# A change to a kernel

A Trainium2 kernel in raw Bass. Each change is traced through the code before it is run; then its result is given, and at the end why.

## The inputs

From the reference program:

~~~python
D_MODEL = 1024
BATCH = 1
SEQ = 512
DEPTH = 1
DEC_BATCH = 8
DEC_SEQ = 16
PAST_LEN = 1024
CHUNK = 64
GLA_BLOCK = 16
EPS = 1e-6
SSD_HEADS = 16
SSD_HEAD_DIM = 64
SSD_INNER = SSD_HEADS * SSD_HEAD_DIM
SSD_GROUPS = 2
SSD_STATE = 128
SSD_CONV = 4
SSD_CONV_DIM = SSD_INNER + 2 * SSD_GROUPS * SSD_STATE
GLA_HEADS = 4
GLA_DK = 128
GLA_DV = 256
GLA_RANK = 16
GLA_TAU = 16.0
ML_HEADS = 4
ML_DK = 256
ML_DV = 256
ML_INNER = ML_HEADS * ML_DV
FFN_HIDDEN = -(-8 * D_MODEL // (3 * 256)) * 256
IN_SPLITS = (SSD_INNER, SSD_CONV_DIM, SSD_HEADS,
             GLA_HEADS * GLA_DK, GLA_HEADS * GLA_DK, GLA_HEADS * GLA_DV,
             GLA_HEADS * GLA_DV, GLA_RANK,
             ML_HEADS * ML_DK, ML_HEADS * ML_DK, ML_INNER,
             ML_HEADS, ML_HEADS, ML_INNER,
             3 * D_MODEL)
IN_DIM = sum(IN_SPLITS)
kernel_name = 'gated_parallel_ssd_gla_mlstm_stream_step'
~~~

The reference program's inputs, by name, type and shape:

~~~text
x_prompt: float32 [1, 512, 1024]
x_sample: float32 [8, 16, 1024]
c_prompt: float32 [1, 1024]
c_sample: float32 [8, 1024]
state_ssd_conv: float32 [1, 8, 3, 1536]
state_ssd: float32 [1, 8, 16, 64, 128]
state_gla: float32 [1, 8, 4, 128, 256]
state_mlstm_c: float32 [1, 8, 4, 256, 256]
state_mlstm_n: float32 [1, 8, 4, 256]
state_mlstm_m: float32 [1, 8, 4]
w_ada: float32 [1, 1024, 6144]
b_ada: float32 [1, 6144]
g_pre_mix: float32 [1, 1024]
g_post_mix: float32 [1, 1024]
g_pre_ffn: float32 [1, 1024]
g_post_ffn: float32 [1, 1024]
w_in: float32 [1, 1024, 12840]
ssd_conv_w: float32 [1, 4, 1536]
ssd_conv_b: float32 [1, 1536]
ssd_dt_bias: float32 [1, 16]
ssd_a_log: float32 [1, 16]
ssd_d: float32 [1, 16]
ssd_norm: float32 [1, 1024]
gla_w_gate: float32 [1, 16, 512]
gla_b_gate: float32 [1, 512]
gla_norm: float32 [1, 1024]
ml_b_i: float32 [1, 4]
ml_b_f: float32 [1, 4]
ml_b_o: float32 [1, 1024]
ml_norm: float32 [1, 1024]
b_branch: float32 [1, 3072]
w_br_ssd: float32 [1, 1024, 1024]
w_br_gla: float32 [1, 1024, 1024]
w_br_ml: float32 [1, 1024, 1024]
w_out: float32 [1, 1024, 1024]
w_ffn_gate: float32 [1, 1024, 2816]
w_ffn_up: float32 [1, 1024, 2816]
w_ffn_down: float32 [1, 2816, 1024]
~~~

## The kernel

This version passes the check below. Parts that the changes do not touch are left out, as marked.

~~~python
from contextlib import ExitStack
import numpy as np
import concourse.bass as bass
from concourse import mybir
F32 = mybir.dt.float32
F32R = mybir.dt.float32r
BF16 = mybir.dt.bfloat16
ALU = mybir.AluOpType
ACT = mybir.ActivationFunctionType
AX = mybir.AxisListType.X
P = 128
D = 1024
KT = D // P
SEQ, DEC_B, DEC_S = 512, 8, 16
T = SEQ + DEC_B * DEC_S
NT = T // P
NPT = SEQ // P
HALF = T // 2
# ... lines 19 to 35 left out
CONST_W = [("ident", P), ("ones", P)]
# ... lines 37 to 47 left out
MASKS = ["ident", "negstp", "negtsp", "negsts", "negtss"]
def constant_table():
    t = {}
    i = np.arange(P)
    t["ident"] = np.eye(P)
# ... lines 53 to 68 left out
    return np.concatenate([np.asarray(t[n], np.float32) for n in [n for n, _ in CONST_W] + MASKS[1:]], axis=1)
class Ctx:
# ... lines 71 to 82 left out
    def clear(self):
        rest = [sem for sem in self.sems.values() if all(sem is not other for other in self.done)]
        with self.nc.Block() as block:
            @block.gpsimd
            def _(pool):
# ... lines 88 to 90 left out
            def _(dve):
# ... lines 92 to 94 left out
            def _(act):
# ... lines 96 to 122 left out
        if self.shared is None or name in self.single:
# ... lines 124 to 151 left out
class Projection:
# ... lines 153 to 155 left out
    def __init__(self, nc, m, chunks, order, pt, pm, gt):
# ... lines 157 to 162 left out
        self.acc = m.ps("acc", [P, 2, 512])
        self.tm_out = m.sb("tm_out", [P, self.RING, CW])
        self.cm_out = m.sb("cm_out", [P, self.RING, HALF])
# ... lines 166 to 174 left out
    def tabulate(self):
# ... lines 176 to 193 left out
        self.splits, self.loads = [[] for _ in range(U)], [[] for _ in range(U)]
# ... lines 195 to 254 left out
        before = [k for k in range(n) if self.slot[k] == s]
# ... lines 256 to 264 left out
    def split_hi(self, act, n, q):
        if self.chunks[n].how in ("wino", "down"):
            return self.block_hi(act, n, q)
        raw, hi, _ = self.buffers(n)
# ... lines 269 to 313 left out
    def unit_out(self, n, x):
        return self.out(self.first[n] + x)[:, 0:HALF]
    def multiply(self, pe, u):
# ... lines 317 to 328 left out
        if c.how == "wino":
            return self.ffn.multiply_quarter(pe, n, x, self.out(u)[:, 0:HALF], self.acc_full)
# ... lines 331 to 337 left out
        if c.kind == "CM":
            half, j = (x // 2, x % 2) if c.how == "up" else (x % 2, x // 2)
            tok, col = slice(half * HALF, (half + 1) * HALF), slice(j * P, (j + 1) * P)
            out = self.out(u)[:, 0:HALF]
# ... lines 342 to 362 left out
    def act_unit(self, act, u):
# ... lines 364 to 374 left out
        acc, read = self.out(u), self.read[self.bank[u]]
        if c.how in self.CM:
# ... lines 377 to 379 left out
            if c.how == "copy_cm":
                nc.scalar.activation(out, acc[:, 0:HALF], ACT.Copy).then_inc(read, 1)
            else:
                b = c.dst // P + x // 2
                nc.scalar.activation(out, acc[:, 0:HALF], ACT.Tanh, bias=self.br_bias[:, b:b + 1], scale=0.5
# ... lines 385 to 393 left out
        elif c.how == "small":
            act.wait_ge(self.acc_full, u + 1)
            nc.scalar.activation(self.small_cm[:, x * HALF:(x + 1) * HALF], acc[0:SMALL, 0:HALF], ACT.Copy
# ... lines 397 to 403 left out
        elif c.how == "wino":
            self.ffn.act_quarter(act, u, n, x, acc[:, 0:HALF], read)
        elif c.how == "up" and x % 2 == 0:
            act.wait_ge(self.acc_full, u + 1)
            self.ffn.gate(act, self.nth[u] // 2, acc[:, 0:HALF], read)
# ... lines 409 to 421 left out
    def act_store(self, act, u):
        n, x = self.units[u]
        c, r = self.chunks[n], self.ring[u]
        if c.how in self.CM:
# ... lines 426 to 428 left out
            act.dma_start(dst[row:row + P, (x % 2) * HALF:(x % 2 + 1) * HALF], self.cm_out[:, r % self.RING, :]
# ... lines 430 to 436 left out
    def dve_unit(self, dve, u):
# ... lines 438 to 442 left out
        acc, read = self.out(u), self.read[self.bank[u]]
# ... lines 444 to 455 left out
        elif c.how == "merge":
            dve.wait_ge(self.acc_full, u + 1)
            self.merge.add(dve, self.nth[u], acc[:, 0:HALF], read)
        elif c.how == "up" and x % 2 == 1:
            dve.wait_ge(self.acc_full, u + 1)
            self.ffn.up(dve, self.nth[u] // 2, acc[:, 0:HALF], read)
        elif c.how == "wino":
            self.dve_late(dve, u - 1)
            self.dve_last(dve, u - 2)
            self.ffn.dve_quarter(dve, u, n, x, acc[:, 0:HALF], read)
# ... lines 466 to 516 left out
class Head(Stage):
    ORDER = [(0, k) for k in range(KT)] + [(2, 0)] + [(1, k) for k in range(KT)]
    def __init__(self, nc, m, consts, mx, proj, conv, acts, c_t, table, masks, table_src, c_all, x_rows, w_ada, b_ada,
                 mods, negs, x, xt):
        self.nc, self.m, self.mx, self.ident, self.proj, self.conv = nc, m, mx, consts("ident"), proj, conv
# ... lines 522 to 555 left out
    def act_start(self, act):
# ... lines 557 to 573 left out
        for part, k in self.ORDER:
# ... lines 575 to 577 left out
            else:
                at = (slice(None), k, slice(0, HALF) if part == 0 else slice(HALF, SEQ))
                last = nc.scalar.activation(self.hi[at], self.xt[at], ACT.Identity, bias=self.mods[:, 0, k, 0:1],
                                            scale=self.mods[:, 1, k, 0:1])
            last.then_inc(E("hi"), 1)
            if (part, k) in ((0, KT - 1), (1, 2)):
                self.proj.take_early(act, 1 if part else 0)
        self.end(act)
    def pool_start(self, pool):
        E, nc, stat = self.m.sem, self.nc, self.stat
        nc.gpsimd.memset(self.power[:], -0.5)
        pool.drain()
        for t in range(NT):
            pool.wait_ge(E("squared"), t + 1)
            nc.gpsimd.tensor_scalar(stat[:, t, 1:2], stat[:, t, 0:1], 1.0 / D, EPS, ALU.mult, ALU.add)
            pool.drain()
            nc.gpsimd.tensor_tensor(stat[:, t, 2:3], stat[:, t, 1:2], self.power[:], ALU.pow).then_inc(E("rstd"), 1)
        self.end(pool)
    def dve_start(self, dve):
        E, nc = self.m.sem, self.nc
        nc.vector.memset(self.c_t[:], 0.0)
        dve.drain()
        dve.wait_ge(E("ct_tr"), 1)
        nc.vector.tensor_copy(self.c_t[:, :, 0:NSTREAM], self.ct_ps).then_inc(E("c_t"), 1)
        for t in range(NT):
            dve.wait_ge(E("rstd"), t + 1)
            nc.vector.tensor_scalar(self.x[:, t], self.x[:, t], self.stat[:, t, 2:3], None, ALU.mult).then_inc(E("xs"), 1)
        self.conv.dve_cols(dve)
        self.proj.warm_lo(dve)
        dve.wait_ge(E("b_in"), 16 * QUADS)
        dve.wait_ge(E("product"), 1)
        nc.vector.tensor_tensor(self.rows[:], self.proj.acc[:, 1], self.bias[:], ALU.add).then_inc(E("rows"), 1)
        dve.wait_ge(E("cols_tr"), 1)
        for j in range(QUADS):
            part, k = j // 2, slice(4 * (j % 2), 4 * (j % 2) + 4)
            cols = self.mx[:, j, 0:4 * 32].rearrange("p (k s) -> p k s", k=4)[:, :, 0:NSTREAM]
            if part == 0:
                nc.vector.tensor_copy(self.mods[:, 0, k], cols)
            else:
                nc.vector.scalar_tensor_tensor(self.mods[:, 1, k], cols, 1.0, over(self.conv.pre_cols[:, k], 2, NSTREAM),
                                               ALU.add, ALU.mult)
        dve.drain().then_inc(E("cols"), 1)
        own = self.xt[:, :, SEQ:T].rearrange("p k (b s) -> p k b s", b=DEC_B)
        wide = lambda part: self.mods[:, part, :, 1:NSTREAM].unsqueeze(3).to_broadcast([P, KT, DEC_B, DEC_S])
        for n, (part, k) in enumerate(self.ORDER):
            if part == 2:
                nc.vector.tensor_tensor(own, own, wide(1), ALU.mult)
                dve.drain()
                nc.vector.tensor_tensor(own, own, wide(0), ALU.add).then_inc(E("moved"), 1)
            dve.wait_ge(E("hi"), n + 1)
            if part == 2:
                at = (slice(None), slice(None), slice(SEQ, T))
            else:
                at = (slice(None), k, slice(0, HALF) if part == 0 else slice(HALF, SEQ))
                nc.vector.tensor_scalar(self.xt[at], self.xt[at], self.mods[:, 1, k, 0:1], self.mods[:, 0, k, 0:1],
                                        ALU.mult, ALU.add)
                dve.drain()
            nc.vector.tensor_tensor(self.lo[at], self.xt[at], self.hi[at].bitcast(F32), ALU.subtract).then_inc(E("lo"), 1)
        self.conv.dve_start(dve)
        self.end(dve)
        dve.wait_ge(E("table_in"), 32)
        nc.vector.tensor_copy(self.masks[:, 0, :], self.ident)
        nc.vector.tensor_copy(self.masks[:, 1:, :], self.negs)
    @property
    def ct_ps(self):
        return self.proj.acc[:, 0, 0:KT * NSTREAM].rearrange("p (k s) -> p k s", k=KT)
    def pe_start(self, pe):
        E, nc = self.m.sem, self.nc
        pe.wait_ge(E("silu"), 1)
        pe.wait_ge(E("ident_in"), 16)
        for k in range(KT):
            last = nc.tensor.transpose(self.ct_ps[:, k, :], self.c_silu[:, k * P:(k + 1) * P],
                                       self.ident[0:NSTREAM, 0:NSTREAM])
        last.then_inc(E("ct_tr"), 1)
        for t in range(NT):
            pe.wait_ge(E("xs"), t + 1)
            for q in range(2):
                if t >= 2:
                    pe.wait_ge(E("turned"), 2 * (t - 2) + q + 1)
                for k in range(4):
                    last = nc.tensor.transpose(self.mx[:, 2 * (t % 2) + q, k * P:(k + 1) * P],
                                               self.x[:, t, (4 * q + k) * P:(4 * q + k + 1) * P], self.ident)
                last.then_inc(E("tr"), 1)
# ... lines 661 to 669 stand in the diff
            rows = slice(32 * j, 32 * j + 32)
            for k in range(4):
# ... lines 672 to 678 stand in the diff
        elif u == 2:
            pe.wait_ge(self.m.sem("lo"), KT + 1 + k + 1)
class Convolution(Stage):
    NC = XBC // P
    NH = DEC_B * HIST
    NR = NH + 5
    STEPS = [("conv", c) for c in range(XBC // P + 2)]
    def __init__(self, nc, m, consts, mx, keep, br_rows, sources, outs, early_rows, keep_cols):
        self.nc, self.m, self.ident, self.mx = nc, m, consts("ident"), mx
        self.sources, self.outs, self.br_rows = sources, outs, br_rows
        self.x_tm, self.b_tm, self.bc_cm, self.br_bias, self.norm_cols, self.g_cols, self.pre_cols = keep
        NC, NH, NR = self.NC, self.NH, self.NR
        self.rows, self.bias_rows = early_rows[0:NR, 0:XBC], early_rows[0:8 * KT, XBC:XBC + P]
        self.cols = keep_cols
        self.raw_p = m.sb("raw_p", [P, 2, HIST + SEQ])
        self.raw_s = m.sb("raw_s", [P, 2, DEC_B, HIST + DEC_S])
        self.sums = m.sb("sums", [P, 2, T])
        self.conv = m.sb("conv", [P, 2, T])
        self.tail = m.sb("tail", [P, 2, HIST + NH])
        self.tail_rows = m.sb("tail_rows", [HIST + NH, NC, P])
        self.flat = mx[:].rearrange("p b n -> p (b n)")
        E = m.sem
        self.rows_in, self.cols_tr, self.cols_ready = E("rows_in"), E("cols_tr"), E("cols_ready")
        self.summed, self.silu_done, self.tok_tr, self.tok_read = E("summed"), E("silu_done"), E("tok_tr"), E("tok_read")
        self.tail_read, self.taken, self.out_stored = E("tail_read"), E("taken"), E("out_stored")
    def bank(self, c):
        return 1 + 2 * (c % 2)
    def sp_start(self, sp):
        NH = self.NH
        for r0, r1, src in ((0, NH, 0), (NH, NH + 4, 1), (NH + 4, self.NR, 2)):
            sp.dma_start(self.rows[r0:r1, :], self.sources[src]).then_inc(self.rows_in, 16)
        r = 0
        for src in self.br_rows:
            n = src.shape[0] // P
            sp.dma_start(self.bias_rows[r:r + n, :], src.rearrange("(c p) -> c p", p=P)).then_inc(self.rows_in, 16)
            r += n
    def pe_start(self, pe):
        pe.wait_ge(self.rows_in, 16 * (3 + len(self.br_rows)))
        for c in range(self.NC):
            self.nc.tensor.transpose(self.mx[:, 5, c * self.NR:(c + 1) * self.NR],
                                     self.rows[:, c * P:(c + 1) * P], self.ident[0:self.NR, 0:self.NR])
        self.nc.tensor.transpose(self.mx[:, 5, 384:384 + 8 * KT], self.bias_rows, self.ident[0:8 * KT, 0:8 * KT]
                                 ).then_inc(self.cols_tr, 1)
    def dve_start(self, dve):
        self.nc.vector.memset(self.raw_p[:, :, 0:HIST], 0.0)
        dve.drain()
    def dve_cols(self, dve):
        nc = self.nc
        dve.wait_ge(self.cols_tr, 1)
        nc.vector.tensor_scalar(self.br_bias[:], self.mx[:, 5, 384:384 + 3 * KT], 0.5, None, ALU.mult)
        nc.vector.tensor_copy(self.norm_cols[:], self.mx[:, 5, 384 + 3 * KT:384 + 6 * KT])
        nc.vector.tensor_copy(self.g_cols[:], self.mx[:, 5, 384 + 6 * KT:384 + 7 * KT])
        nc.vector.tensor_copy(self.pre_cols[:], self.mx[:, 5, 384 + 7 * KT:384 + 8 * KT])
        nc.vector.tensor_copy(self.cols[:], self.mx[:, 5, 0:self.NC * self.NR].rearrange(
            "p (c r) -> p c r", c=self.NC)).then_inc(self.cols_ready, 1)
        dve.wait_ge(self.cols_ready, 1)
    def take(self, act, c, half, acc, read):
        nc, s = self.nc, c % 2
        if half == 0:
            if c >= 2:
                act.wait_ge(self.summed, c - 1)
            nc.scalar.activation(self.raw_p[:, s, HIST:HIST + HALF], acc[:, 0:HALF], ACT.Copy).then_inc(read, 1)
            return
        cut = SEQ - HALF
        nc.scalar.activation(self.raw_p[:, s, HIST + HALF:], acc[:, 0:cut], ACT.Copy)
        nc.scalar.activation(self.raw_s[:, s, :, HIST:], acc[:, cut:HALF].rearrange("p (b t) -> p b t", b=DEC_B),
                             ACT.Copy).then_inc(read, 1)
        act.drain().then_inc(self.taken, 1)
    def dve(self, dve, step):
        _, c = step
        if c >= self.NC:
            return
        nc, NH, NR, s = self.nc, self.NH, self.NR, c % 2
        raw_p, raw_s, sums, tail = self.raw_p, self.raw_s, self.sums, self.tail
        col = self.cols[:, c, :]
        nc.vector.tensor_copy(raw_s[:, s, :, 0:HIST], col[:, 0:NH].rearrange("p (b r) -> p b r", b=DEC_B))
        dve.drain()
        dve.wait_ge(self.taken, c + 1)
        if c >= 2:
            dve.wait_ge(self.silu_done, c - 1)
# ... lines 759 to 790 left out
    def pe(self, pe, step):
# ... lines 792 to 799 left out
        if c < KT + 2:
            for t in range(NT):
                nc.tensor.transpose(self.flat[:, at + t * P:at + (t + 1) * P],
                                    self.result(c)[:, t * P:(t + 1) * P], self.ident)
        pe.wait_ge(self.summed, c + 1)
        nc.tensor.transpose(self.flat[0:HIST + self.NH, at + T:at + T + P], self.tail[:, c % 2, :], self.ident
# ... lines 806 to 818 left out
class Ssd(Stage):
# ... lines 820 to 877 left out
    def sp(self, sp, step):
# ... lines 879 to 889 left out
        elif kind == "b":
            _, i, g = step
# ... lines 892 to 930 left out
    def act(self, act, step):
# ... lines 932 to 952 left out
        elif kind in ("a", "b"):
            _, i, g = step
# ... lines 955 to 1033 left out
    def dve(self, dve, step):
# ... lines 1035 to 1074 left out
        elif kind == "a":
            _, i, g = step
# ... lines 1077 to 1089 left out
        elif kind == "b":
            _, i, g = step
# ... lines 1092 to 1154 left out
    def pe_dmat(self, pe, i, g, half):
# ... lines 1156 to 1161 left out
        nc.tensor.matmul(out, self.masks("ident"), over(self.masks("negst" + late), 1, 4), start=True, stop=False)
# ... lines 1163 to 1180 left out
    def pe(self, pe, step):
# ... lines 1182 to 1200 left out
        elif kind == "a":
            _, i, g = step
# ... lines 1203 to 1223 left out
        elif kind == "b":
            _, i, g = step
# ... lines 1226 to 1236 left out
        elif kind == "turn":
            pe.wait_ge(E("state"), 2 * self.LAST)
            pe.wait_ge(E("dexp"), 4 * NT)
            for k in range(8):
                last = nc.tensor.transpose(mx[:, 1 + k // 4, (k % 4) * P:(k % 4 + 1) * P],
                                           self.state[:, k * P:(k + 1) * P], self.consts("ident"))
            last.then_inc(E("p_tr"), 1)
        elif kind == "s0":
# ... lines 1245 to 1249 left out
            for c, b in enumerate(self.STREAM_BANKS):
                if it:
                    pe.wait_ge(E("s_new"), 4 * (it - 1) + c + 1)
                for j in range(4):
                    last = nc.tensor.transpose(mx[:, b, j * P:(j + 1) * P], self.s_in[it % 2][:, c, j, :],
                                               self.consts("ident"))
# ... lines 1256 to 1276 left out
class Gla(Stage):
# ... lines 1278 to 1513 left out
    def dve(self, dve, step):
# ... lines 1515 to 1529 left out
        elif kind == "tile":
            for i, t in self.active(step):
                n = self.NL[i]
                if t == 0:
# ... lines 1534 to 1536 left out
                    nc.vector.tensor_tensor(self.att[:, i % 2], self.heads(self.mx[:, 0, :]),
                                            over(self.consts("ident"), 1, H), ALU.mult).then_inc(E("diag_read"), 1)
# ... lines 1539 to 1603 left out
    def pe_tile(self, pe, i, t):
        E, nc, n, H = self.m.sem, self.nc, self.NL[i], self.H
        qk, v, ident = self.qk[:, i % 2], self.v[:, i % 2], self.consts("ident")
# ... lines 1607 to 1631 left out
        if t == n + 3:
# ... lines 1633 to 1637 left out
            for h in range(H):
                last = nc.tensor.transpose(self.mx[:, 1, h * P:(h + 1) * P], self.kt[:, h, :], ident)
# ... lines 1640 to 1661 left out
class Mlstm(Stage):
# ... lines 1663 to 1792 left out
    def act(self, act, step):
# ... lines 1794 to 1825 left out
        elif kind == "head" and step[2] < H:
            _, i, h = step
# ... lines 1828 to 1897 left out
    def dve(self, dve, step):
# ... lines 1899 to 1952 left out
        elif kind == "head":
            _, i, h = step
# ... lines 1955 to 2012 left out
    def row_matrix(self, i, mask, k):
        out, late = self.mx[:, 1, :], "s" if i == self.LAST else "p"
        self.nc.tensor.matmul(out, self.masks("ident"), over(self.masks(mask + late), 1, self.H), start=True, stop=False)
        for h in range(self.H):
            last = self.nc.tensor.matmul(out[:, h * P:(h + 1) * P], over(k[:, h], 1, P), self.consts("ident"),
                                         start=False, stop=(h == self.H - 1))
        return last
    def pe(self, pe, step):
        E, nc, kind, H, mx = self.m.sem, self.nc, step[0], self.H, self.mx
        ident = self.consts("ident")
# ... lines 2023 to 2050 left out
        elif kind == "wts":
# ... lines 2052 to 2054 left out
            for b in range(2):
                for j in range(4 * b, 4 * b + 4):
                    last = nc.tensor.transpose(mx[:, 3 + b, (j % 4) * P:(j % 4 + 1) * P], self.qk[:, i % 2, 1, j, :],
                                               ident)
# ... lines 2059 to 2063 left out
        elif kind == "head":
            _, i, h = step
# ... lines 2066 to 2087 left out
        elif step == ("turn", 0):
            pe.wait_ge(E("late_in"), 32)
            pe.wait_ge(E("end_arg"), NT)
            for j in range(2 * H):
                last = nc.tensor.transpose(mx[:, 0, 256 + j * DEC_B:256 + (j + 1) * DEC_B],
                                           self.n0[:, j // 2, (j % 2) * P:(j % 2 + 1) * P], ident[0:DEC_B, 0:DEC_B])
# ... lines 2094 to 2099 left out
            for h in range(H):
                for a in range(2):
                    for c in range(2):
                        last = nc.tensor.transpose(mx[:, self.STREAM_BANKS[h], (2 * a + c) * P:(2 * a + c + 1) * P],
                                                   self.ct[:, h, c, a * P:(a + 1) * P], ident)
# ... lines 2105 to 2121 left out
        elif kind == "s0":
# ... lines 2123 to 2126 left out
            for c, b in enumerate(self.STREAM_BANKS):
                if it:
                    pe.wait_ge(E("c_new"), 4 * (it - 1) + c + 1)
                for a in range(2):
                    for v in range(2):
                        last = nc.tensor.transpose(mx[:, b, (2 * a + v) * P:(2 * a + v + 1) * P],
                                                   self.state(it)[:, c, v, a * P:(a + 1) * P], ident)
# ... lines 2134 to 2158 left out
class AdaRest(Stage):
# ... lines 2160 to 2162 left out
    def __init__(self, nc, m, consts, mx, c_t, w_ada, b_ada, mod, mod_cols, g_cols, more):
        self.mx, self.ident, self.mod_cols, self.g_cols = mx, consts("ident"), mod_cols, g_cols
        self.nc, self.m, self.c_t, self.mod, self.acc = nc, m, c_t, mod, mx[:, 5, :]
# ... lines 2166 to 2206 left out
    def pe(self, pe, step):
        if step[0] == "cols":
            pe.wait_ge(self.row_done, self.NG)
            for part in range(2):
                if part:
                    pe.wait_ge(self.m.sem("cols_tr"), 1)
                for k in range(KT):
                    g, j, c = self.quad(part, k)
                    rows = slice(32 * j, 32 * j + 32)
                    self.nc.tensor.transpose(self.turned(k // 4)[:, part, k % 4], self.rows[rows, g, c:c + P],
                                                    self.ident[rows, rows])
# ... lines 2218 to 2244 left out
class Small(Stage):
    STEPS = [("small", 0)]
    def __init__(self, nc, m, consts, mx, small_cm, small_tm, last_unit, proj):
        self.nc, self.m, self.mx, self.ident = nc, m, mx, consts("ident")
        self.small_cm, self.small_tm, self.last_unit, self.proj = small_cm, small_tm, last_unit, proj
    def over(self, eng):
        pass
    def pe(self, pe, step):
        for u in (self.last_unit - 1, self.last_unit):
            pe.wait_ge(self.proj.read[u % 2], u // 2 + 1)
        for t in range(NT):
            last = self.nc.tensor.transpose(self.mx[:, 0, t * SMALL:(t + 1) * SMALL],
                                            self.small_cm[:, t * P:(t + 1) * P], self.ident[0:SMALL, 0:SMALL])
# ... lines 2258 to 2267 left out
class Merge(Stage):
    NB, RING = 3, 4
    STEPS = [("rows", i, t) for i in range(3) for t in range(NT)]
    def __init__(self, nc, m, consts, mx, ys, gt, norm_cols, acts, proj, first):
        self.nc, self.m, self.mx, self.ident = nc, m, mx, consts("ident")
        self.ys, self.gt, self.norm_cols, self.proj, self.first = ys, gt, norm_cols, proj, first
# ... lines 2274 to 2277 left out
        proj.raw_x = m.sb("raw_x", [P, 2, KT, CW])
        self.y = m.sb("y", [P, 2, D])
        self.gate = m.sb("gate", [P, self.RING, HALF])
        self.tmp = m.sb("tmp", [P, 2, HALF])
# ... lines 2282 to 2291 left out
    def load_gate(self, sp, k):
# ... lines 2293 to 2299 left out
        sp.dma_start(self.gate[:, k % self.RING], self.gt[row:row + P, (k % 2) * HALF:(k % 2 + 1) * HALF]
# ... lines 2301 to 2307 left out
    def pe(self, pe, step):
        E = self.m.sem
        _, i, t = step
# ... lines 2311 to 2314 left out
        for k in range(KT):
            last = self.nc.tensor.transpose(self.mx[:, 2 * (n % 2) + k // 4, (k % 4) * P:(k % 4 + 1) * P],
                                            self.y[:, n % 2, k * P:(k + 1) * P], self.ident)
# ... lines 2318 to 2323 left out
    def act(self, act, step):
        E = self.m.sem
        _, i, t = step
# ... lines 2327 to 2334 left out
    def dve(self, dve, step):
        E = self.m.sem
        _, i, t = step
# ... lines 2338 to 2352 left out
    def add(self, dve, nth, acc, read):
        E, nc = self.m.sem, self.nc
        i, c = nth // 16, nth % 16
        at = (slice(None), c // 2, slice((c % 2) * HALF, (c % 2 + 1) * HALF))
# ... lines 2357 to 2366 left out
    def split(self, nth):
        c = nth % 16
        at = (slice(None), c // 2, slice((c % 2) * HALF, (c % 2 + 1) * HALF))
        return self.acts[0][at], self.acts[1][at], self.merged[at]
    def split_hi(self, act, nth):
        E = self.m.sem
        hi, _, src = self.split(nth)
# ... lines 2374 to 2381 left out
class Norm(Stage):
    STEPS = [(k, t) for t in range(NT) for k in ("root", "sum", "scale", "turn")]
    def __init__(self, nc, m, consts, mx, mod, g_post, x_rows, mod_cols, acts, proj, x1_rows):
        self.x1_rows = x1_rows
        self.nc, self.m, self.mx, self.ident = nc, m, mx, consts("ident")
        self.mod, self.g_post, self.x_rows, self.mod_cols, self.acts, self.proj = mod, g_post, x_rows, mod_cols, acts, proj
        self.mix, self.res = m.sb("mix", [P, 2, D]), m.sb("res", [P, D])
        m.sb("rest", [P, 2, D])
        with ExitStack() as after:
            own = Ctx(nc, after, "")
            self.f1, self.temps = own.sb("ff_f1", [P, 2, 2, T], F32R), own.sb("ff_temps", [P, 8, HALF])
        self.yf = m.sb("yf", [P, KT, T])
        self.h, self.junk = m.sb("h", [P, D]), m.sb("junk", [P, D])
        self.sg = m.sb("sg", [P, 2, HALF])
# ... lines 2396 to 2499 left out
    def pe(self, pe, step):
# ... lines 2501 to 2504 left out
        for q in range(2):
            if t >= 2:
                pe.wait_ge(E("tr_read"), 2 * (t - 2) + q + 1)
            for k in range(4):
                last = nc.tensor.transpose(self.mx[:, 2 * (t % 2) + q, k * P:(k + 1) * P],
                                           self.h[:, (4 * q + k) * P:(4 * q + k + 1) * P], self.ident)
# ... lines 2511 to 2513 left out
class Ffn(Stage):
# ... lines 2515 to 2519 left out
    def __init__(self, nc, m, norm, mod, g_post, y_rows, proj):
        self.nc, self.m, self.norm, self.mod, self.g_post, self.y_rows, self.proj = nc, m, norm, mod, g_post, y_rows, proj
        proj.read += [m.sem("read%d" % b) for b in range(2, 8)]
        self.t_hi, self.t_lo = m.sb("t_hi", [P, 4, 4, HALF], F32R), m.sb("t_lo", [P, 4, 4, HALF], F32R)
        self.total = m.sb("total", [P, NT, D])
        self.fs, self.s1, self.temps = (proj.f0, norm.f1), proj.s1, norm.temps
        self.sg, self.f = norm.sg, proj.mo_bias[:, 0:2 * HALF].rearrange("p (s t) -> p s t", s=2)
# ... lines 2527 to 2532 left out
        self.x1 = [yf[:, 0:D], yf[:, D:2 * D], raw[:, 0], raw[:, 1], temps[:, 8 * HALF - D:]]
# ... lines 2534 to 2558 left out
    def place(self, part, n, x):
        j = self.proj.chunks[n].dst
        half = x // 2
        return self.fs[(j // 2) % 2][:, part, j % 2, half * HALF:(half + 1) * HALF]
# ... lines 2563 to 2579 left out
        E, nc, proj = self.m.sem, self.nc, self.proj
# ... lines 2581 to 2596 left out
    def multiply_quarter(self, pe, n, x, out, acc_full):
        nc, (hi, lo) = self.nc, self.norm.acts
        whi, wlo = self.proj.block(self.proj.hi, n, x), self.proj.block(self.proj.lo, n, x)
        second = slice(HALF, 2 * HALF)
        if x in (1, 0, 5):
            ks, tok = (slice(4, 8), slice(0, HALF)) if x == 0 else (slice(0, 4), slice(0, HALF)) if x == 1 else \
# ... lines 2603 to 2630 left out
        E, nc, proj, w = self.m.sem, self.nc, self.proj, self.proj.chunks[n].dst - self.FIRST
# ... lines 2632 to 2708 left out
    def t_part(self, k):
        l, half = self.T_PARTS[k]
        return self.norm.yf[:, 4 * l:4 * l + 4, half * HALF:(half + 1) * HALF]
# ... lines 2712 to 2795 left out
def layer(nc, products, consts, masks, act_hi, act_lo, proj, a, outs, c_t, mod, scratch, shared, x_rows, y_rows):
# ... lines 2797 to 2856 left out
    proj.mo_bias_in = sems.sem("mo_bias")
    proj.head, proj.conv, proj.merge, proj.norm, proj.ffn, proj.mx = head, conv, merge, norm, ffn, mx
# ... lines 2859 to 2866 left out
    n_conv = sum(s is conv for s, _ in plan)
# ... lines 2868 to 2915 left out
    with nc.Block() as block:
        @block.scalar
        def _(act):
# ... lines 2919 to 2926 left out
        def _(dve):
# ... lines 2928 to 2935 left out
        def _(pool):
# ... lines 2937 to 2955 left out
        def _(pe):
# ... lines 2957 to 2964 left out
        def _(sp):
# ... lines 2966 to 3046 left out
            x, xt = e.sb("hd_x", [P, NT, D]), e.sb("hd_xt", [P, KT, T])
# ... lines 3048 to 3052 left out
        proj = Projection(nc, m, chunks, order, pt, pm, gt)
        branch = lambda c: [n for n in range(3) if c is chunks[proj.first_of("merge") + 4 * n + c.dst // CW]][0]
        proj.acts = lambda c: proj.merge.yt[branch(c)] if c.how == "merge" else own
        small_cm, small_tm = m.sb("small_cm", [SMALL, T]), m.sb("small_tm", [P, NT, SMALL])
        proj.mo_bias = m.sb("mo_bias", [P, D])
        proj.br_bias, norm_cols = m.sb("br_bias", [P, 3 * KT]), m.sb("norm_cols", [P, 3 * KT])
        g_cols, mod_cols = m.sb("g_cols", [P, KT]), m.sb("mod_cols", [P, 2, KT, NSTREAM])
        pre_cols, mods = m.sb("pre_cols", [P, KT]), m.sb("mods", [P, 2, KT, NSTREAM])
        proj.small_cm, proj.f0, proj.s1 = small_cm, f0, s1
# ... lines 3062 to 3084 left out
~~~

## The check

Each version is built for the chip and then run in the instruction-level simulator with its race detector on. The run must end, and the outputs must be finite and agree with the reference within bounds. A version can fail by a data race, a semaphore race, a deadlock, NaN or inf, wrong values, a read of memory that it has not written, or a refusal by the build. The simulator fills memory that was never written with NaN and refuses most reads of bytes that still belong to an earlier tile.

## Change 1, to the kernel above

~~~diff
--- before.py
+++ after.py
@@ -661,9 +661,12 @@
         self.conv.pe_start(pe)
         pe.wait_ge(E("c_t"), 1)
         for k in range(KT):
+            if k >= 5:
+                self.pe_busy(pe, 10)
             pe.wait_ge(self.w_in(k), 16 if k < 3 else 32)
             last = ada_product(nc, self.proj.acc[:, 1], self.c_t, self.w[:, k], k)
         last.then_inc(E("product"), 1)
+        self.pe_busy(pe, 4)
         pe.wait_ge(E("rows"), 1)
         pe.wait_ge(E("turned"), 2 * NT)
         for j in range(QUADS):
@@ -672,7 +675,11 @@
                 last = nc.tensor.transpose(self.mx[:, j, k * 32:(k + 1) * 32], self.rows[rows, k * P:(k + 1) * P],
                                            self.ident[rows, rows])
         pe.drain().then_inc(E("cols_tr"), 1)
+        self.pe_busy(pe, 10)
         self.end(pe)
+    def pe_busy(self, pe, n):
+        for _ in range(n):
+            self.nc.tensor.matmul(self.proj.acc[:, 0, 0:P], self.ident, self.ident, start=True, stop=True)
     def ready(self, pe, u, x, k):
         if x == 0:
             pe.wait_ge(self.m.sem("lo"), k + 1)
~~~

### Trace

1. The diff, in order.
 - Hunk 1a: inside the `for k in range(KT)` loop of `Head.pe_start`, `pe_busy(pe, 10)` for k = 5, 6, 7, giving 30 matmuls.
 - Hunk 1b: `pe_busy(pe, 4)` between the `product` increment and `pe.wait_ge(E("rows"), 1)`.
 - Hunk 2a: `pe_busy(pe, 10)` after `pe.drain().then_inc(E("cols_tr"), 1)` and before `self.end(pe)`.
 - Hunk 2b: the helper, writing `self.proj.acc[:, 0, 0:P]` from `self.ident` twice. No semaphore, tile or wait is added or removed.

2. Legality. `acc` is `m.ps("acc", [P, 2, 512])`, so index 0 is one 2 KiB bank per partition and columns 0:128 take 512 bytes of it. Both operands are 128 by 128, giving M = 128, K = 128, N = 128. `row_matrix` already passes `consts("ident")` as a moving matmul operand, and `Head` transposes use it as a full 128 by 128 operand. TensorE writes only PSUM, and this output is PSUM. The operand form closes.

3. Who writes `ident` before the first busy matmul? `pe.wait_ge(E("ident_in"), 16)` stands before the `ct_ps` transposes, early on the same queue. The DVE only reads `self.ident` in the printed code (the `masks` copy). These two readers of `ident` do not conflict.

4. Can the busy write overtake a read of `ct_ps`? With NSTREAM = 9 (one prefill stream plus eight decode streams) and KT = 8, `ct_ps` is `acc[:, 0, 0:72]`, inside the columns now overwritten. The DVE reads it in `nc.vector.tensor_copy(self.c_t[:, :, 0:NSTREAM], self.ct_ps).then_inc(E("c_t"), 1)`. The increment is attached to the reading instruction and so fires at its completion. PE executes `pe.wait_ge(E("c_t"), 1)` before k = 0, hence before the first busy call at k = 5. No later printed read of `ct_ps` exists. Ordered.

5. Does `start=True` break the open accumulation? At k = 0..4 the products add into `self.proj.acc[:, 1]`. At k = 5 ten matmuls with `start=True` hit bank 0, then product 5 resumes in bank 1; the same at 6 and 7. The Trainium skill's PSUM page says the clear covers the 2 KiB bank of the output, over the quadrants written, and only that bank. Bank 1 keeps its bits, so products 5, 6 and 7 still add.

6. The four matmuls after `product`. The DVE may at that moment run `tensor_tensor(self.rows[:], self.proj.acc[:, 1], self.bias[:], ALU.add)`. It reads bank 1 while PE writes bank 0. The collision rule is per bank and quadrant, so there is no conflict. ACT `turned` work reads `mx` banks, which are separate.

7. The signal itself: `last.then_inc(E("product"), 1)` uses `last` from `ada_product`, and the helper neither returns nor rebinds it. `product` still means that the k = 7 product has completed.

8. The ten matmuls after `cols_tr`. DVE then reads `mx[:, j, ...]`, untouched by them. Is someone reading bank 0 of `acc` here? ACT and DVE unit readers wait `self.acc_full, u + 1` in the printed branches, and those increments belong to projection units, whose `multiply` comes after `pe_start` on PE. The bodies of `take_early` and `warm_lo` are left out; no printed line gives them bank 0 data at this time.

9. What of the first unit that writes bank 0 after the busy matmuls? It is another PE write. The TensorE page states that matmuls start and complete in program order, so its result lands last. Old values cannot be summed in provided the unit starts its own group; that line is left out, though bank 0 already held the `ct_ps` transposes before the change, with set bits and data.

10. Row tiles. The `cols_tr` transposes use 32-row slices `rows` into `mx` bank j. The full-array busy matmuls write a different bank, so two row tiles never meet in one bank. The drain also stands between them and hunk 2a.

11. Deadlock: the helper waits on nothing, and `w_in`, `rows` and `turned` are awaited in the old order. `self.end(pe)` is unseen. If it signals before the last busy matmul completes, only `ident` and bank 0 are still in use, and the next printed writer of bank 0 is PE itself.

12. Weighing: the riskiest new access is the overwrite of `ct_ps` columns in bank 0, and `pe.wait_ge(E("c_t"), 1)` closes it. The values written are finite and discarded. The outputs should be unchanged, so the forecast is a pass, with small doubt from the unseen `take_early` and `end`.

Verdict before the run: it passes the check (chance of passing: 94 in 100).

### Result

The version passed the check. It also gave the right result on a Trainium2 chip.

## Why change 1 passed

A near version failed with a data race:

~~~text
RaceCondition: Single-core race (core 0)
WRITE(pj_act_hi) without proper synchronization with prior op READ(hd_x) which is PE instruction #138, but this WRITE is only synchronized with PE instructions through #136.
Prior Instruction I-8064 :  PE Matmult out=[dt.float32@pj_acc_set:[[1024, 128], [1, 320]]] in=[dt.float32@hd_x_set:[[5120, 128], [1, 320]], dt.float32@table_set:[[1810, 128], [1, 128]]] start_tensor_calc=True stop_tensor_calc=True tile_size=(128, 128) tile_position=(0, 0) 
[cut]
~~~

From that version to this one:

~~~diff
--- before.py
+++ after.py
@@ -663,9 +663,9 @@
         for k in range(KT):
             if k >= 5:
-                self.pe_busy(pe, 8)
+                self.pe_busy(pe, 10)
             pe.wait_ge(self.w_in(k), 16 if k < 3 else 32)
             last = ada_product(nc, self.proj.acc[:, 1], self.c_t, self.w[:, k], k)
         last.then_inc(E("product"), 1)
-        self.pe_busy(pe, 3)
+        self.pe_busy(pe, 4)
         pe.wait_ge(E("rows"), 1)
         pe.wait_ge(E("turned"), 2 * NT)
@@ -676,9 +676,9 @@
                                            self.ident[rows, rows])
         pe.drain().then_inc(E("cols_tr"), 1)
-        self.pe_busy(pe, 9)
+        self.pe_busy(pe, 10)
         self.end(pe)
     def pe_busy(self, pe, n):
         for _ in range(n):
-            self.nc.tensor.matmul(self.proj.acc[:, 0, 0:HALF], self.ident, self.x[:, 0, 0:HALF], start=True, stop=True)
+            self.nc.tensor.matmul(self.proj.acc[:, 0, 0:P], self.ident, self.ident, start=True, stop=True)
     def ready(self, pe, u, x, k):
         if x == 0:
~~~

The place most open to a break is the group of ten matmuls placed after `pe.drain().then_inc(E("cols_tr"), 1)`. The `cols_tr` increment does not cover their completion, so consumers released through `cols_tr` may run beside them. That is safe because `pe_busy` reads only `self.ident` and writes only bank 0 of `acc`. No printed line rewrites `ident` in the head, and the DVE read of `ct_ps` ended before `pe.wait_ge(E("c_t"), 1)` passed.

The near version read `self.x[:, 0, 0:HALF]`. Its message names a PE matmul with `hd_x` as input and 320 columns, racing with a write of `pj_act_hi`. The checker reports this as a conflict between the two names, so they share bytes; the allocation is left out. `Head.act_start` writes `self.hi`, likely that write. The earlier groups precede the `cols_tr` drain on PE, so the unprotected read is likely in the group after it: the write was ordered through PE #136, the read was #138. Instruction #138 cannot be placed by count, since `ada_product` is not printed.

The deciding rule is the message's: a write must be ordered after every earlier read of its bytes. Changing the operand removes that read; the counts 8, 3, 9 becoming 10, 4, 10 do not.

The trace in hindsight. Step 11 decided it: after the last signal "only `ident` and bank 0 are still in use", with step 3 on who touches `ident` and step 4 on `ct_ps`. Recounted: 3 × 10 = 30 matmuls inside the loop, 8 × 9 = 72 columns of `ct_ps`, 128 × 4 = 512 bytes per partition. NSTREAM = 9 was inferred, and `1:NSTREAM` beside `DEC_B` supports it. Steps 8, 9 and 11 rested on left-out lines (`take_early`, `warm_lo`, the start flag of the first unit, `end`); the pass settles these doubts for this version in the simulator, and the right result on the chip agrees. The trace did not ask whether an operand's SBUF is reused later.

To carry over. When filler matmuls are added after the last signal a queue gives, check each operand they read, as well as the output, for a later writer of the same bytes, including a buffer under another name, that is released by that earlier signal.
